# A change to a kernel

A Trainium2 kernel in raw Bass. Each change is traced through the code before it is run; then its result is given, and at the end why.

## The inputs

From the reference program:

~~~python
D_MODEL = 1024
BATCH = 1
SEQ = 512
DEPTH = 1
HEAD_DIM = 64
MIX_WIDTH = D_MODEL
DIFF_VDIM = 2 * HEAD_DIM
DIFF_HEADS = (MIX_WIDTH // 2) // DIFF_VDIM
SB_HEADS = (MIX_WIDTH // 2) // HEAD_DIM
DIFF_QK = DIFF_HEADS * 2 * HEAD_DIM
DIFF_V = DIFF_HEADS * DIFF_VDIM
SB_W = SB_HEADS * HEAD_DIM
IN_COLS = 2 * DIFF_QK + DIFF_V + 3 * SB_W
Q_BLOCK = 128
N_GROUPS = 4
EXPERTS_PER_GROUP = 8
TOP_K_IN_GROUP = 2
D_EXPERT = 256
N_MOD = 6
EPS = 1e-6
kernel_name = "hymba_diff_stickbreak_hmoe_block"
_drawn_inputs = setup_inputs
def setup_inputs(seed: int = 0) -> dict:
    key = jax.random.key(seed)
    ks = jax.random.split(key, 24)
    f32 = jnp.float32
    L, D, d = DEPTH, D_MODEL, HEAD_DIM
    G, E, F = N_GROUPS, EXPERTS_PER_GROUP, D_EXPERT
    nrm = lambda k, shape, s: jax.random.normal(k, shape, f32) * s
    return {
        "x": nrm(ks[0], (BATCH, SEQ, D), 1.0),
        "c": nrm(ks[1], (BATCH, D), 1.0),
        "w_ada": nrm(ks[2], (L, D, N_MOD * D), 0.5 * D ** -0.5),
        "b_ada": nrm(ks[3], (L, N_MOD * D), 0.02),
        "g_attn": 1.0 + nrm(ks[4], (L, D), 0.05),
        "w_in": nrm(ks[5], (L, D, IN_COLS), D ** -0.5),
        "q_norm_g": 1.0 + nrm(ks[6], (L, d), 0.05),
        "k_norm_g": 1.0 + nrm(ks[7], (L, d), 0.05),
        "lambda_q1": nrm(ks[8], (L, d), 0.1),
        "lambda_k1": nrm(ks[9], (L, d), 0.1),
        "lambda_q2": nrm(ks[10], (L, d), 0.1),
        "lambda_k2": nrm(ks[11], (L, d), 0.1),
        "diff_out_g": 1.0 + nrm(ks[12], (L, DIFF_VDIM), 0.05),
        "sb_out_g": 1.0 + nrm(ks[13], (L, d), 0.05),
        "w_out": nrm(ks[14], (L, MIX_WIDTH, D), MIX_WIDTH ** -0.5),
        "g_ffn": 1.0 + nrm(ks[15], (L, D), 0.05),
        "w_group": nrm(ks[16], (L, D, G), D ** -0.5),
        "b_group": nrm(ks[17], (L, G), 0.01),
        "w_erouter": nrm(ks[18], (L, G, D, E), D ** -0.5),
        "b_expert": nrm(ks[19], (L, G, E), 0.01),
        "w1": nrm(ks[20], (L, G, E, D, F), D ** -0.5),
        "w3": nrm(ks[21], (L, G, E, D, F), D ** -0.5),
        "w2": nrm(ks[22], (L, G, E, F, D), F ** -0.5),
    }
def setup_inputs(seed=0):
    import zlib
    import numpy as np
    out = dict(_drawn_inputs(seed))
    spreads = {}
    factors = {'g_attn': 3.439,
     'q_norm_g': 6.832,
     'k_norm_g': 7.317,
     'lambda_q1': 4.368,
     'lambda_k1': 8.0,
     'lambda_q2': 8.0,
     'diff_out_g': 5.338,
     'sb_out_g': 4.548,
     'g_ffn': 3.164,
     'b_group': 8.0,
     'b_expert': 8.0}
    for name, (base, spread) in spreads.items():
        noise = np.random.default_rng([zlib.crc32(name.encode()), seed]).standard_normal(out[name].shape)
        drawn = base * np.exp(spread * noise) if base else spread * noise
        out[name] = __import__('jax').numpy.asarray(drawn.astype(out[name].dtype))
    for name, factor in factors.items():
        out[name] = (out[name] * factor).astype(out[name].dtype)
    return out
~~~

## The kernel

This version passes the check below. Parts that the changes do not touch are left out, as marked.

~~~python
from contextlib import ExitStack
# ... lines 2 to 7 stand in the diff
ACT = mybir.ActivationFunctionType
X = mybir.AxisListType.X
P = 128
T = 512
D = 1024
NT = T // P
KD = D // P
HD = 64
DH = 4
# ... lines 17 to 19 left out
E = G * EG
# ... lines 21 to 24 left out
MAXOV = 2 * T // (C + 1)
NQ = E // 2
NQOV = (MAXOV + 1) // 2
# ... lines 28 to 34 left out
XT_BANK = (2, 3, 4, 5, 6, 7, 1, 2)
def plan_jobs():
    head = [("qk", n) for n in range(8)] + [("v", t, 0) for t in range(NT)] + [("gate", 0, 0), ("gate", 0, 1)]
    steps = {s: [] for s in range(20)}
    halves = [(job, part) for job in [("sq", n) for n in range(4)] + [("sk", n) for n in range(4)]
              + [("v", n, 1) for n in range(NT)] for part in range(2)]
    for s in range(16):
        for _ in range(2 if s < 8 else 1):
# ... lines 43 to 45 left out
    steps[9] += [(("gate", 1, 0), None), (("shift_router",), None)]
    steps[11].append((("gate", 1, 1), None))
    ended = {s: [job for job, part in steps[s] if part != 0] for s in range(20)}
    order = head + [job for s in range(20) for job in ended[s]]
    return head, steps, ended, {j: n for n, j in enumerate(order)}
# ... lines 51 to 55 left out
def plan_transposes():
# ... lines 57 to 61 left out
    return order, {w: n for n, w in enumerate(order)}
def plan_releases(job_no):
    freed, count = {}, [0, 0]
    for job, n in sorted(job_no.items(), key=lambda kv: kv[1]):
        if job[0] == "qk":
            freed[job] = ("qk", job[1] + 1)
# ... lines 68 to 71 left out
def hymba_block(nc, x, c, w_ada, b_ada, g_attn, w_in, q_norm_g, k_norm_g, lambda_q1, lambda_k1,
                lambda_q2, lambda_k2, diff_out_g, sb_out_g, w_out, g_ffn, w_group, b_group,
                w_erouter, b_expert, w1, w3, w2, out):
    head_jobs, step_parts, step_jobs, job_no = plan_jobs()
    job_at = {n: job for job, n in job_no.items()}
    T_order, T_no = plan_transposes()
    freed = plan_releases(job_no)
    xn_dram = nc.dram_tensor("xn_rows", (T, D), F32, kind="Internal").ap()
    y_dram = nc.dram_tensor("pair_rows", (2 * T, D), F32, kind="Internal").ap()
# ... lines 81 to 98 stand in the diff
        small = sb("small", [P, 296])
        router_row = sb("router_row", [1, 2, NR])
        tri_bf = sb("tri_bf", [P, P], BF16)
        ones_bf = sb("ones_bf", [P, P], BF16)
# ... lines 103 to 115 stand in the diff
        x2T = work[:, 2048:4096].rearrange("p (r k) -> p r k", r=2)
        onehot = work[:, 2048:3072].rearrange("p (c s) -> p c s", c=2 * NT)
        rows = work[:, 4096:6144].rearrange("p (r k) -> p r k", r=2)
        heT = work[:, 0:2048].rearrange("p (r k) -> p r k", r=2)
        ysb = work[:, 2048:4096].rearrange("p (r k) -> p r k", r=2)
        gact, ge_act = work[:, 6144:6144 + F], work[:, 6144 + F:6144 + 2 * F]
        rt = work[:, 6656:8192]
        geT = rt[:, 0:FC * P]
        hT_f = hT[:].rearrange("p a b -> p (a b)")
        qk_f = qkT[:].rearrange("p a b -> p (a b)")
        val_f = val[:].rearrange("p a b -> p (a b)")
        mix_f = mixT[:].rearrange("p a b -> p (a b)")
        slots = [
            (hT_f[:, 0:2048], hT_f[:, 2048:4096], stage[:, 2, 0:2048]),
            (qk_f[:, 0:2048], qk_f[:, 2048:4096], qk_f[:, 4096:6144]),
            (qk_f[:, 6144:8192], val_f[:, 0:2048], val_f[:, 2048:4096]),
            (stage[:, 0, 0:2048], stage[:, 0, 2048:4096], stage[:, 1, 0:2048]),
            (mix_f[:, 0:2048], mix_f[:, 2048:4096], stage[:, 1, 2048:4096]),
            (alibi[:].rearrange("p a b -> p (a b)"), obuf[:].rearrange("p a b -> p (a b)"), stage[:, 2, 2048:4096]),
        ]
# ... lines 136 to 143 stand in the diff
        def fin_pair(t):
            n = t * 2048
            return stage[:].rearrange("p a b -> p (a b)")[:, n:n + 2048].rearrange("p (k n) -> p k n", k=2)
        at = [0]
        def cols(n):
            at[0] += n
            return small[:, at[0] - n:at[0]]
# ... lines 151 to 153 left out
        mod = cols(32).rearrange("p (v k) -> p v k", v=4)
# ... lines 155 to 158 left out
        mx, nmx, lsum, rl = (cols(4).rearrange("p (r m) -> p r m", r=2) for _ in range(4))
# ... lines 160 to 167 left out
        banks = ctx.enter_context(nc.psum_tensor("banks", [P, 8, 512], F32))
        zps = [banks[:, 3 * r:3 * r + 3, :].rearrange("p b k -> p (b k)") for r in range(2)]
        x_in, c_in, params_in, gate_bias_in = sem("x_in"), sem("c_in"), sem("params_in"), sem("gate_bias_in")
        first_in = [sem(f"first_in{n}") for n in range(8)]
        mod_params_in = sem("mod_params_in")
        piece_in = [sem("piece_in0"), sem("piece_in1")]
        quarter_in = [sem("quarter_in0"), sem("quarter_in1")]
        scale_used = sem("scale_used")
        consts_ready, memset_ready = sem("consts_ready"), sem("memset_ready")
# ... lines 177 to 183 stand in the diff
        qk_act, qk_dve, v_ready = sem("qk_act"), sem("qk_dve"), sem("v_ready")
        alibi_ready, lam_ready = sem("alibi_ready"), sem("lam_ready")
        score_done, max_ready, exp_ready, prob_ready = (sem(n) for n in (
            "score_done", "max_ready", "exp_ready", "prob_ready"))
        T_done, probT_ready, pv_done = sem("T_done"), sem("probT_ready"), sem("pv_done")
        o_copied, o_sums, o_rstd, o_ready, oT_done, mix_ready = (sem(n) for n in (
            "o_copied", "o_sums", "o_rstd", "o_ready", "oT_done", "mix_ready"))
        z_done, ln_ready, soft_raw, soft_ready, tri_done, stick_raw, stick_ready, spv_done = (sem(n) for n in (
            "z_done", "ln_ready", "soft_raw", "soft_ready", "tri_done", "stick_raw", "stick_ready", "spv_done"))
        y_done, y_scaled, x2_ready = sem("y_done"), sem("y_scaled"), sem("x2_ready")
        xnb_ready, xn_stored, fT_done, x2T_ready, logits_done = (sem(n) for n in (
            "xnb_ready", "xn_stored", "fT_done", "x2T_ready", "logits_done"))
        wrA_ready, row_ready, gate_ready = sem("wrA_ready"), sem("row_ready"), sem("gate_ready")
        g_exp_in, g_exp, d_in, d_exp = sem("g_exp_in"), sem("g_exp"), sem("d_in"), sem("d_exp")
        masks_ready, rank_done, onehot_ready, table_done, table_ready = (sem(n) for n in (
            "masks_ready", "rank_done", "onehot_ready", "table_done", "table_ready"))
        plan_ready = sem("plan_ready")
        w1_in, w3_in, w2_in = ([sem(f"w{k}_in{n}") for n in range(R)] for k in (1, 3, 2))
        rows_in = [sem("rows_in0"), sem("rows_in1")]
        rows_zero = sem("rows_zero")
        eT_done, he_mul, heT_ready, h_done, silu_ready, ge_ready, geT_done, geT_ready, ye_done, ysb_ready = (
            sem(n) for n in ("eT_done", "he_mul", "heT_ready", "h_done", "silu_ready", "ge_ready", "geT_done",
                             "geT_ready", "ye_done", "ysb_ready"))
        y_stored = [sem("y_stored0"), sem("y_stored1")]
        pairs_in = [sem(f"pairs_in{n}") for n in range(NT)]
        fin_a, fin_b, fin_c, out_stored = sem("fin_a"), sem("fin_b"), sem("fin_c"), sem("out_stored")
        eps_ready, consts_dve, lam_exp = sem("eps_ready"), sem("consts_dve"), sem("lam_exp")
        act_chain, dve_chain, pool_chain = sem("act_chain"), sem("dve_chain"), sem("pool_chain")
# ... lines 212 to 221 left out
        def piece(n):
            w = stage[:, n % 2, :].rearrange("p (k n) -> p k n", k=KD if n < 6 else 4)
            return w, piece_in[n % 2], 16 * (n // 2 + 1)
        def quarter(v, i):
            n = 4 * (v - 2) + i
            w = stage[:, 2, (n % 2) * 2048:(n % 2 + 1) * 2048].rearrange("p (k n) -> p k n", k=2)
# ... lines 228 to 230 left out
        scale_w = [stage[:, 2, :].rearrange("p (k n) -> p k n", k=4),
                   stage[:, 1, :].rearrange("p (k n) -> p k n", k=4)]
# ... lines 233 to 242 left out
        for g in range(G):
            params.append((wr[:, :, G + g * EG:G + (g + 1) * EG], w_erouter[:, g].rearrange("l (p k) e -> (l p) k e", k=KD)))
        for n, v in enumerate((lambda_q1, lambda_k1, lambda_q2, lambda_k2)):
            params.append((lam_in[:, n, :], row(v)))
        for m in range(2):
            part = slice(m * HD, (m + 1) * HD)
            params.append((gqk[part, 0:1], q_norm_g.rearrange("l (p o) -> (l p) o", o=1)))
# ... lines 250 to 255 stand in the diff
        def _(sp):
            def ada_quarter(dst, v, i):
                sp.dma_start(dst[i // 2][:, 2 * (i % 2):2 * (i % 2) + 2, :],
                             ada_v[:, 2 * i:2 * i + 2, v * D:(v + 1) * D]).then_inc(first_in[4 * v + i], 16)
            sp.wait_ge(c_in, 16)
            for i in range(4):
                ada_quarter(shift_w, SHIFT_A, i)
# ... lines 263 to 265 left out
            for n in range(8):
                if n == 1:
                    sp.wait_ge(scale_used, KD)
                if n >= 2:
                    sp.wait_ge(job_done, job_no[IN_LAST[n - 2]] + 1)
                dst, arrived, _ = piece(n)
                src = in_v[:, :, n * 512:(n + 1) * 512] if n < 6 else out_v[:, 4 * (n - 6):4 * (n - 6) + 4, :]
                sp.dma_start(dst, src).then_inc(arrived, 16)
# ... lines 274 to 286 left out
            sp.wait_ge(job_done, job_no[("v", 3, 1)] + 1)
# ... lines 288 to 324 left out
        def _(pool):
            chain = [0]
            def link(ins):
                chain[0] += 1
                ins.then_inc(pool_chain, 1)
                pool.wait_ge(pool_chain, chain[0])
# ... lines 331 to 341 left out
            link(g.iota(ramp, pattern=[[-1, T]], base=3 * P, channel_multiplier=1))
            for h in range(DH):
                slope = 2.0 ** (-8.0 * (h + 1) / DH)
                link(g.tensor_scalar(alibi[:, h, :], ramp, -slope, None, ALU.mult))
                g.affine_select(out=alibi[:, h, :], in_=alibi[:, h, :], pattern=[[-1, T]], compare_op=ALU.is_ge,
                                fill=-1e30, base=3 * P, channel_multiplier=1).then_inc(alibi_ready, 1)
            link(g.iota(ramp[:, 0:P], pattern=[[1, P]], base=0, channel_multiplier=0))
            g.tensor_copy(slot_iota, ramp[:, 0:P]).then_inc(memset_ready, 1)
# ... lines 350 to 354 left out
            g.tensor_copy(rev, ints[:, 72:80]).then_inc(memset_ready, 1)
            link(g.iota(ints[:, 48:56], pattern=[[T, 2], [P, NT]], base=1, channel_multiplier=1))
            g.tensor_copy(pair_id, ints[:, 48:56]).then_inc(memset_ready, 1)
            for n, v in enumerate((GATE_A, GATE_F)):
                g.dma_start(gates[:, n, :], row(b_ada[:, v * D:(v + 1) * D])).then_inc(gate_bias_in, 16)
            for v in range(GATE_A, GATE_F + 1):
                for i in range(4):
# ... lines 362 to 367 stand in the diff
            def mask_tiles(v, r, ready):
                v0 = v[:, r, :]
                a = v0[:, 0:1024].rearrange("p (b k) -> p b k", b=2)[:, :, 0:P]
                g.affine_select(out=a, in_=a, pattern=[[0, 2], [1, P]], compare_op=ALU.is_gt, fill=0.0,
                                base=0, channel_multiplier=-1)
                a = v0[:, 896:1152].rearrange("p (b k) -> p b k", b=2)
# ... lines 374 to 382 left out
            for w in range(2 * NT - 1):
                pool.wait_ge(y_scaled, w + 1)
                xh = xr[:, w // 2, (w % 2) * 512:(w % 2) * 512 + 512]
                g.tensor_tensor(xh, xh, obuf[:, w % 2, :], ALU.add).then_inc(x2_ready, 1)
# ... lines 387 to 390 left out
            def gather(q, r):
                g.indirect_dma_start(rows[:, r, :], None, xn_dram,
                                     bass.IndirectOffsetOnAxis(ap=tables[:, 0, q:q + 1], axis=0),
                                     bounds_check=T - 1, oob_is_err=False).then_inc(rows_in[r], 16)
            def scatter(q, r):
                g.indirect_dma_start(y_dram, bass.IndirectOffsetOnAxis(ap=tables[:, 1, q:q + 1], axis=0),
                                     ysb[:, r, :], None,
                                     bounds_check=2 * T - 1, oob_is_err=False).then_inc(y_stored[r], 16)
# ... lines 399 to 417 left out
        def _(act):
            chain = [0]
            def link(ins):
                chain[0] += 1
                ins.then_inc(act_chain, 1)
                act.wait_ge(act_chain, chain[0])
# ... lines 424 to 429 left out
            for dst, src in params:
                act.dma_start(dst, src).then_inc(params_in, 16)
# ... lines 432 to 434 left out
            for t in range(NT):
                link(a.activation(hT_f[:, 0:D], xr[:, t, :], ACT.Square, accum_out=ssx[:, t:t + 1]))
            link(a.activation(rx, ssx, ACT.Ln, bias=eps, scale=1.0 / D))
            link(a.activation(rx, rx, ACT.Exp, scale=-0.5))
            for t in range(NT):
                a.activation(xn[:, t, :].rearrange("p (k j) -> p k j", k=KD),
# ... lines 441 to 457 stand in the diff
                    act.wait_ge(qk_dve, n - 1)
                link(a.activation(rqk[:, n % 2, :], banks[:, 2 + n % 2, :], ACT.Ln, bias=eps, scale=1.0 / HD))
                a.activation(rqk[:, n % 2, :], rqk[:, n % 2, :], ACT.Exp, scale=-0.5).then_inc(rqk_ready, 1)
            def job_evac(job):
                n = job_no[job]
                src = banks[:, n % 2, :]
                if job[0] == "v":
                    act.wait_ge(job_done, n + 1)
                    a.activation(val[:, job[1], job[2] * 512:job[2] * 512 + 512], src, ACT.Copy).then_inc(bank_free[n % 2], 1)
                elif job[0] == "sq":
                    act.wait_ge(job_done, n + 1)
                    a.activation(qkT[:, 8 + job[1], :], src, ACT.Copy, scale=HD ** -0.5).then_inc(bank_free[n % 2], 1)
                elif job[0] == "sk":
# ... lines 471 to 479 stand in the diff
            def exp_unit(u):
                h, i = u // NT, u % NT
                act.wait_ge(max_ready, u + 1)
                for m in range(2):
                    v = prob[:, u % 2, m, 0:(i + 1) * P]
                    ins = a.activation(v, v, ACT.Exp, bias=nmx[:, u % 2, m:m + 1], accum_out=lsum[:, u % 2, m:m + 1])
                ins.then_inc(exp_ready, 1)
            def probT_evac(u):
# ... lines 488 to 491 left out
                a.activation(probT[:, u % 2, 0:(i + 1) * P], banks[:, 6, 0:(i + 1) * P], ACT.Copy).then_inc(probT_ready, 1)
            def out_rstd(f):
                n = 4 if f < DH else 8
                act.wait_ge(o_sums, f + 1)
                link(a.activation(ro[:, f % 2, 0:n], sso[:, f % 2, 0:n], ACT.Ln, bias=eps, scale=n / 512.0))
                a.activation(ro[:, f % 2, 0:n], ro[:, f % 2, 0:n], ACT.Exp, scale=-0.5).then_inc(o_rstd, 1)
            def mix_evac(f):
                act.wait_ge(T_done, T_no[("fin", f)] + 1)
                if f == DH:
                    act.wait_ge(job_done, job_no[("gate", 1, 1)] + 1)
                a.activation(mixT[:, f, :], banks[:, 6, :], ACT.Copy,
                             scale=out_g[:, f // DH:f // DH + 1]).then_inc(mix_ready, 1)
            def softplus_parts(n):
# ... lines 505 to 509 left out
                link(a.activation(v, v, ACT.Exp, scale=-1.0))
                a.activation(v, v, ACT.Ln, bias=1.0).then_inc(ln_ready, 1)
# ... lines 512 to 539 left out
            for t in range(NT):
                act.wait_ge(x2_ready, 2 * t + 2)
                link(a.activation(obuf[:, 2:4, :].rearrange("p a b -> p (a b)"), xr[:, t, :], ACT.Square,
                                  accum_out=ss2[:, t:t + 1]))
                link(a.activation(r2[:, t:t + 1], ss2[:, t:t + 1], ACT.Ln, bias=eps, scale=1.0 / D))
                link(a.activation(r2[:, t:t + 1], r2[:, t:t + 1], ACT.Exp, scale=-0.5))
                if t >= 2:
                    act.wait_ge(xn_stored, 16 * t)
                a.activation(xnb[:, t % 2, :].rearrange("p (k j) -> p k j", k=KD),
                             xr[:, t, :].rearrange("p (j k) -> p k j", k=KD), ACT.Copy,
                             scale=r2[:, t:t + 1]).then_inc(xnb_ready, 1)
# ... lines 551 to 557 left out
            def gate_pair(n):
# ... lines 559 to 561 left out
                a.activation(geT, banks[:, 3, 0:FC * P], ACT.Copy).then_inc(geT_ready, 1)
# ... lines 563 to 569 left out
            for t in range(NT):
                act.wait_ge(pairs_in[t], 16)
                a.activation(fin_pair(t)[:, 1, :], fin_pair(t)[:, 1, :], ACT.Copy,
                             scale=wpair[:, 1, t:t + 1]).then_inc(fin_a, 1)
        @block.vector
        def _(dve):
            chain = [0]
            def link(ins):
                chain[0] += 1
                ins.then_inc(dve_chain, 1)
                dve.wait_ge(dve_chain, chain[0])
            v = nc.vector
            def accumulate(dst, src, k, first):
                s = cs[:, k:k + 1]
                if first:
                    return v.tensor_scalar(dst, src, s, None, ALU.mult)
                return v.scalar_tensor_tensor(out=dst, in0=src, scalar=s, in1=dst, op0=ALU.mult, op1=ALU.add)
# ... lines 587 to 597 left out
            v.memset(halves[0:HD, 0:HD], 1.0).then_inc(consts_dve, 1)
            v.memset(halves[HD:P, HD:P], 1.0).then_inc(consts_dve, 1)
# ... lines 600 to 602 left out
            def ada_quarter(vec, i):
                if i == 0 and vec in (2, 3):
                    dve.wait_ge(col_a, 1)
                if i == 0 and vec == 4:
                    dve.wait_ge(job_done, job_no[("gate", 0, 1)] + 1)
                if i == 0 and vec == 5:
                    dve.wait_ge(job_done, job_no[("col", 2)] + 1)
                n, src, arrived, value = quarter(vec, i)
                dve.wait_ge(arrived, value)
                link(accumulate(acc[:, vec % 2, :], src[:, 0, :], 2 * i, i == 0))
                accumulate(acc[:, vec % 2, :], src[:, 1, :], 2 * i + 1, False).then_inc(ada_used, 1)
                dve.wait_ge(ada_used, n + 1)
            dve.wait_ge(mod_params_in, 32)
            dve.wait_ge(col_a, 1)
            v.tensor_tensor(mod[:, 0, :], banks[:, 0, 0:8], b_col[:, 0, :], ALU.add)
            link(v.tensor_tensor(mod[:, 1, :], banks[:, 0, 8:16], b_col[:, 1, :], ALU.add))
# ... lines 619 to 631 stand in the diff
            link(v.tensor_scalar(gqk[:, 0:1], gqk[:, 0:1], HD ** -0.5, None, ALU.mult))
            link(v.tensor_scalar(out_g[:, 0:1], out_g[:, 0:1], 1.0 - LAMBDA_INIT, None, ALU.mult))
            dve.wait_ge(lam_exp, 1)
# ... lines 635 to 650 stand in the diff
                src = banks[:, n % 2, :]
                if job[0] == "gate":
                    dve.wait_ge(gate_bias_in, 32)
                    dve.wait_ge(job_done, n + 1)
                    dst = gates[:, job[1], job[2] * 512:job[2] * 512 + 512]
                    v.tensor_tensor(dst, src, dst, ALU.add).then_inc(bank_free[n % 2], 1)
                elif job[0] == "col":
                    dve.wait_ge(job_done, n + 1)
                    w = job[1]
                    v.tensor_tensor(mod[:, w, :], src[:, 0:8], b_col[:, w, :], ALU.add).then_inc(bank_free[n % 2], 1)
                    dve.wait_ge(bank_free[n % 2], freed[job][1])
                    if w == 3:
                        link(v.scalar_tensor_tensor(out=mod[:, 3, :], in0=mod[:, 3, :], scalar=1.0,
                                                    in1=g_col[:, 1, :], op0=ALU.add, op1=ALU.mult))
                        v.tensor_tensor(wrA[:], wr[:], mod[:, 3, :].unsqueeze(2).to_broadcast([P, KD, NR]),
                                        ALU.mult).then_inc(wrA_ready, 1)
                elif job[0] == "shift_router":
                    dve.wait_ge(job_done, n + 1)
                    v.tensor_tensor(router_row[0:1, 1, :], src[0:1, 0:NR], router_row[0:1, 0, :],
                                    ALU.add).then_inc(bank_free[n % 2], 1)
            for job in head_jobs:
                job_evac(job)
            def max_unit(u):
# ... lines 674 to 680 left out
                for m in range(2):
                    ins = v.tensor_tensor_reduce(out=prob[:, u % 2, m, 0:W], in0=banks[:, 2 + 2 * (u % 2) + m, 0:W],
                                                 in1=alibi[:, h, T - W:T], scale=1.0, scalar=-3e38,
                                                 op0=ALU.add, op1=ALU.max, accum_out=mx[:, u % 2, m:m + 1])
                link(ins)
                v.tensor_scalar(nmx[:, u % 2, :], mx[:, u % 2, :], -1.0, None, ALU.mult).then_inc(max_ready, 1)
            def combine_unit(u):
# ... lines 688 to 691 left out
                link(v.tensor_scalar(rl[:, u % 2, 1:2], rl[:, u % 2, 1:2], neglam, None, ALU.mult))
                p0, p1 = prob[:, u % 2, 0, 0:W], prob[:, u % 2, 1, 0:W]
                link(v.tensor_scalar(p1, p1, rl[:, u % 2, 1:2], None, ALU.mult))
                v.scalar_tensor_tensor(out=p0, in0=p0, scalar=rl[:, u % 2, 0:1], in1=p1,
                                       op0=ALU.mult, op1=ALU.add).then_inc(prob_ready, 1)
            def out_sums(f):
# ... lines 698 to 702 left out
                o = obuf[:, f % 2, :]
# ... lines 704 to 707 left out
                sq = obuf[:, 2 + f % 2, :]
                link(v.tensor_tensor(sq, o, o, ALU.mult))
                v.tensor_reduce(sso[:, f % 2, 0:n], sq.rearrange("p (g w) -> p g w", g=n), X,
                                ALU.add).then_inc(o_sums, 1)
            def out_scale(f):
# ... lines 713 to 715 left out
                v.tensor_tensor(obuf[:, 2 + f % 2, :].rearrange("p (g w) -> p g w", g=n),
                                obuf[:, f % 2, :].rearrange("p (g w) -> p g w", g=n),
                                ro[:, f % 2, 0:n].unsqueeze(2).to_broadcast([P, n, w]), ALU.mult).then_inc(o_ready, 1)
            def softplus(n):
                dve.wait_ge(ln_ready, n + 1)
                v.scalar_tensor_tensor(out=soft[:, n % 2, :], in0=zps[n % 2][:, 0:ZCOLS], scalar=0.0,
                                       in1=soft[:, n % 2, :], op0=ALU.max, op1=ALU.add).then_inc(soft_raw, 1)
# ... lines 723 to 748 left out
            for w in range(2 * NT):
# ... lines 750 to 754 left out
                v.tensor_tensor(obuf[:, w % 2, :], banks[:, w % 5, :], gates[:, 0, (w % 2) * 512:(w % 2) * 512 + 512],
                                ALU.mult).then_inc(y_scaled, 1)
# ... lines 757 to 761 left out
            v.tensor_tensor(xh, xh, obuf[:, (2 * NT - 1) % 2, :], ALU.add).then_inc(x2_ready, 1)
# ... lines 763 to 804 left out
            v.tensor_tensor(ge, lg[:, :, 0:G], b3(kmax, G), ALU.subtract).then_inc(g_exp_in, 1)
# ... lines 806 to 812 left out
            v.tensor_tensor(dlt, kmax, m1, ALU.subtract).then_inc(d_in, 1)
# ... lines 814 to 818 left out
            v.tensor_tensor(masks[:, 2, :, :], masks[:, 0, :, :], masks[:, 1, :, :], ALU.add).then_inc(masks_ready, 1)
# ... lines 820 to 851 left out
            v.tensor_tensor(hot_col, hot_col, pair_id.unsqueeze(2).to_broadcast([P, 2 * NT, NCOL]),
                            ALU.mult).then_inc(onehot_ready, 1)
# ... lines 854 to 861 left out
            v.tensor_tensor(tables[:, 0, :], found, free, ALU.add).then_inc(table_ready, 1)
            dve.wait_ge(table_ready, 1)
            over = rt[0:1, 0:2 * NQOV * E].rearrange("p (b e) -> p b e", e=E)
            nover = sel[0:1, 0, 0:2 * NQOV]
            link(v.tensor_tensor(over, incl[0:1, :].unsqueeze(1).to_broadcast([1, 2 * NQOV, E]),
                                 b_iota[0:1, :].unsqueeze(2).to_broadcast([1, 2 * NQOV, E]), ALU.is_le))
            link(v.tensor_reduce(nover, over, X, ALU.add))
            link(v.tensor_scalar(plan[0:1, 0:2 * NQOV], nover, float(E - 1), None, ALU.min))
            last = plan[0:1, 2 * NQOV:2 * NQOV + 1]
            link(v.tensor_scalar(last, incl[0:1, E - 1:E], 1.0, None, ALU.add))
            v.tensor_scalar(last, last, 1, None, ALU.logical_shift_right).then_inc(plan_ready, 1)
            dve.wait_ge(g_exp, 1)
            link(v.tensor_reduce(gsum, ge, X, ALU.add))
            link(v.reciprocal(ggate, gsum))
            dve.wait_ge(d_exp, 1)
            link(v.tensor_scalar(den, dlt, 1.0, None, ALU.add))
            link(v.reciprocal(den, den))
            link(v.tensor_tensor(wpair[:, 0, :], den, ggate, ALU.mult))
            link(v.tensor_tensor(wpair[:, 1, :], wpair[:, 0, :], dlt, ALU.mult))
            def modulate(n, r):
                dve.wait_ge(eT_done, n)
                dst = heT[:, r, :].rearrange("p (k t) -> p k t", k=KD)
                src = banks[:, 0:2, :].rearrange("p b (k t) -> p (b k) t", t=P)
                v.tensor_tensor(dst, src, mod[:, 3, :].unsqueeze(2).to_broadcast([P, KD, P]), ALU.mult).then_inc(he_mul, 1)
                dve.wait_ge(he_mul, n)
                v.tensor_tensor(dst, dst, mod[:, 2, :].unsqueeze(2).to_broadcast([P, KD, P]), ALU.add).then_inc(heT_ready, 1)
            def gated(n):
                dve.wait_ge(silu_ready, n)
                v.tensor_tensor(ge_act, gact, banks[:, 2, F:2 * F], ALU.mult).then_inc(ge_ready, 1)
            def y_evac(n, r):
                dve.wait_ge(ye_done, n)
                v.tensor_tensor(ysb[:, r, :], banks[:, 4 + 2 * r:6 + 2 * r, :].rearrange("p b k -> p (b k)"),
                                gates[:, 1, :], ALU.mult).then_inc(ysb_ready, 1)
# ... lines 895 to 917 left out
            for t in range(NT):
                dve.wait_ge(pairs_in[t], 16)
                v.scalar_tensor_tensor(out=xr[:, t, :], in0=fin_pair(t)[:, 0, :], scalar=wpair[:, 0, t:t + 1],
                                       in1=xr[:, t, :], op0=ALU.mult, op1=ALU.add).then_inc(fin_b, 1)
                dve.wait_ge(fin_b, t + 1)
                dve.wait_ge(fin_a, t + 1)
                v.tensor_tensor(xr[:, t, :], xr[:, t, :], fin_pair(t)[:, 1, :], ALU.add).then_inc(fin_c, 1)
        @block.tensor
        def _(pe):
            mm = nc.tensor.matmul
            pe.wait_ge(consts_ready, 4)
            pe.wait_ge(consts_dve, 5)
            def x_T(k):
                for t in range(NT):
                    ins = nc.tensor.transpose(banks[:, XT_BANK[k], t * P:(t + 1) * P], xn[:, t, k * P:(k + 1) * P], ident)
                ins.then_inc(xT_done, 1)
            def column_sums(v, used):
                pe.wait_ge(used, KD)
                for k in range(KD):
                    ins = mm(banks[:, 0, 8 * v + k:8 * v + k + 1],
                             acc[:, v, :].rearrange("p (j k) -> p k j", k=KD)[:, k, :], ones[:, 0:1],
                             start=(v + k == 0), stop=True, skip_group_check=True)
                return ins
            column_sums(0, shift_used)
            pe.wait_ge(xn_ready, NT)
# ... lines 943 to 952 stand in the diff
            def run(job, part=None):
                ks = range(KD) if part is None else range(part * KD // 2, (part + 1) * KD // 2)
                n = job_no[job]
                bank = banks[:, n % 2, :]
                if n >= 2 and part != 1:
                    wait_freed(job_at[n - 2])
                kind = job[0]
                if kind in ("qk", "sq", "sk"):
                    n_in, ch = {"qk": (job[1] // 4, job[1] % 4), "sq": (3, job[1]), "sk": (4, job[1])}[kind]
                    w, arrived, value = piece(n_in)
                    pe.wait_ge(arrived, value)
                    for k in ks:
                        ins = mm(bank, w[:, k, ch * P:(ch + 1) * P], hT[:, k, :], start=(k == 0), stop=(k == KD - 1))
                elif kind == "v":
                    w, arrived, value = piece(2 if job[2] == 0 else 5)
                    pe.wait_ge(arrived, value)
                    for k in ks:
                        ins = mm(bank, hT[:, k, job[1] * P:(job[1] + 1) * P], w[:, k, :], start=(k == 0), stop=(k == KD - 1))
                elif kind == "gate":
                    v = 2 if job[1] == 0 else 5
                    pe.wait_ge(ada_used, 4 * (v - 1))
                    ins = mm(bank, ones, acc[:, v % 2, job[2] * 512:job[2] * 512 + 512], start=True, stop=True)
                elif kind == "col":
                    v = job[1] + 1
                    pe.wait_ge(ada_used, 4 * (v - 1))
                    for k in range(KD):
                        ins = mm(bank[:, k:k + 1], acc[:, v % 2, :].rearrange("p (j k) -> p k j", k=KD)[:, k, :],
                                 ones[:, 0:1], start=(k == 0), stop=True, skip_group_check=True)
                elif kind == "shift_router":
                    wait_freed(("col", 2))
                    for k in range(KD):
                        ins = mm(bank[0:1, 0:NR], mod[:, 2, k:k + 1], wr[:, k, :], start=(k == 0), stop=(k == KD - 1))
                if part != 0:
                    ins.then_inc(job_done, 1)
            def qk_norm(n):
                pe.wait_ge(sq_ready, n + 1)
# ... lines 989 to 996 stand in the diff
                h, i = u // NT, u % NT
                W = (i + 1) * P
                if u == 0:
                    pe.wait_ge(qk_dve, 8)
                    pe.wait_ge(rqk_ready, 8)
                if u >= 2:
                    pe.wait_ge(max_ready, u - 1)
                for m in range(2):
                    q = qkT[m * HD:(m + 1) * HD, h, i * P:(i + 1) * P]
                    k = qkT[m * HD:(m + 1) * HD, 4 + h, 0:W]
                    ins = mm(banks[:, 2 + 2 * (u % 2) + m, 0:W], q, k, start=True, stop=True)
# ... lines 1008 to 1019 left out
            def pv(u):
# ... lines 1021 to 1027 left out
                for kb in range(i + 1):
                    ins = mm(banks[:, 7, i * P:(i + 1) * P], probT[:, u % 2, kb * P:(kb + 1) * P],
# ... lines 1030 to 1032 left out
            def fin_T(f):
                pe.wait_ge(o_ready, f + 1)
                T_free(T_no[("fin", f)])
                o = obuf[:, 2 + f % 2, :]
# ... lines 1037 to 1039 left out
            def stick_scores(n):
                pair, s = n // 2, n % 2
                if n == 0:
                    wait_freed(job_at[len(job_no) - 2])
                    wait_freed(job_at[len(job_no) - 1])
# ... lines 1045 to 1049 left out
                for kb in (0, 1, 3, 2):
                    W = T - kb * P
                    k = qkT[s * HD:(s + 1) * HD, 12 + pair, kb * P:(kb + 1) * P]
                    q = qkT[s * HD:(s + 1) * HD, 8 + pair, kb * P:T]
                    ins = mm(zps[n % 2][:, ZOFF[kb]:ZOFF[kb] + W], k, q, start=(kb != 3), stop=True,
                             skip_group_check=True)
                ins.then_inc(z_done, 1)
            def stick_sums(n):
                pe.wait_ge(soft_ready, n + 1)
                for kb in range(NT):
                    for j in range(kb, NT):
                        W = T - j * P
                        o = ZOFF[kb] + (j - kb) * P
                        ins = mm(zps[n % 2][:, o:o + W], negtri if j == kb else negones,
                                 soft[:, n % 2, ZOFF[j]:ZOFF[j] + W], start=False, stop=True, skip_group_check=True)
                ins.then_inc(tri_done, 1)
            def stick_pv(n):
# ... lines 1067 to 1070 left out
                for i in range(NT):
                    for kb in range(i + 1):
                        o = ZOFF[kb] + (i - kb) * P
                        ins = mm(banks[:, 7, i * P + s * HD:i * P + (s + 1) * HD], stick[:, n % 2, o:o + P],
# ... lines 1075 to 1077 left out
            def out_proj(w, ks=range(KD)):
                t, half = w // 2, w % 2
                if ks[0] == 0:
                    if w == 0:
                        for n in (6, 7):
                            _, arrived, value = piece(n)
                            pe.wait_ge(arrived, value)
# ... lines 1085 to 1172 left out
            def expert_T(n, arrived, r):
                pe.wait_ge(arrived[0], arrived[1])
# ... lines 1175 to 1180 left out
            def expert_h(n, place, value, r):
                pe.wait_ge(heT_ready, n)
                for up, arrived, ws in ((0, w1_in, w1s), (1, w3_in, w3s)):
                    pe.wait_ge(arrived[place], value)
# ... lines 1185 to 1195 left out
            def expert_y(n, n_free, place, value, r):
                pe.wait_ge(geT_ready, n)
                pe.wait_ge(w2_in[place], value)
# ... lines 1199 to 1249 left out
~~~

## The check

Each version is built for the chip and then run in the instruction-level simulator with its race detector on. The run must end, and the outputs must be finite and agree with the reference within bounds. A version can fail by a data race, a semaphore race, a deadlock, NaN or inf, wrong values, a read of memory that it has not written, or a refusal by the build. The simulator fills memory that was never written with NaN and refuses most reads of bytes that still belong to an earlier tile. The race detector takes semaphore waits and drains, with what follows from them, as order. Queue order serves between TensorE's matmuls and transposes, except in the row-tile case below; on another engine it does not order a compute instruction's write after an earlier compute instruction's read, whatever the distance. It also counts as data races, when nothing orders them, two engines on one PSUM bank and 32-partition quadrant, reads included; two matmuls from different row tiles of one tiling mode into one bank and quadrant; and two Pool instructions in which different Q7 cores both read or both write the same 16 partitions, the cores being counted from each operand's start partition. A wait on an engine's compute instruction covers its earlier compute instructions. Most reads of SBUF or PSUM bytes last written under another tensor's name are refused, padding included.

## Change 1, to the kernel above

~~~diff
--- before.py
+++ after.py
@@ -2,6 +2,7 @@
 import concourse.bass as bass
 from concourse import mybir
 F32 = mybir.dt.float32
+F32R = mybir.dt.float32r
 BF16 = mybir.dt.bfloat16
 I32 = mybir.dt.int32
 ALU = mybir.AluOpType
@@ -81,18 +82,24 @@
     with ExitStack() as ctx:
         def sb(name, shape, dt=F32):
             return ctx.enter_context(nc.sbuf_tensor(name, shape, dt))
+        placed = {}
+        def placed_sb(name, shape):
+            placed[name] = (nc.sbuf_base + 31) // 32 * 32
+            return sb(name, shape)
+        def rounded(name, shape, over, column=0):
+            return nc.alloc_sbuf_tensor_at(name, shape, F32R, offset=placed[over] + 4 * column)
         def sem(name):
             return ctx.enter_context(nc.semaphore(name))
         xr = sb("xr", [P, NT, D])
-        stage = sb("stage", [P, 3, 4096])
+        stage = placed_sb("stage", [P, 3, 4096])
         hT = sb("hT", [P, KD, T])
-        qkT = sb("qkT", [P, 16, T])
+        qkT = placed_sb("qkT", [P, 16, T])
         val = sb("val", [P, NT, 1024])
-        mixT = sb("mixT", [P, KD, T])
+        mixT = placed_sb("mixT", [P, KD, T])
         gates = sb("gates", [P, 2, D])
         alibi = sb("alibi", [P, DH, T])
-        work = sb("work", [P, 8192])
-        obuf = sb("obuf", [P, 4, T])
+        work = placed_sb("work", [P, 8192])
+        obuf = placed_sb("obuf", [P, 4, T])
         consts = sb("consts", [P, 6, P])
         wr = sb("wr", [P, KD, NR])
         wrA = sb("wrA", [P, KD, NR])
@@ -103,13 +110,19 @@
         tables = sb("tables", [P, 2, NCOL], I32)
         ints = sb("ints", [P, 96], I32)
         plan = sb("plan", [1, 2 * NQOV + 2], I32)
+        hT_hi = rounded("hT_hi", [P, KD, T], "qkT", 8 * T)
+        hT_lo_parts = [rounded("hT_lo0", [P, 4, T], "mixT"), rounded("hT_lo1", [P, 4, T], "obuf")]
+        w_hi = rounded("w_hi", [P, KD, 512], "work", 4096)
+        w_lo_parts = rounded("w_lo", [P, 2, 4096], "stage")
+        def hT_lo(k):
+            return hT_lo_parts[k // 4][:, k % 4, :]
         ident, negtri, negones, ones, halves, slot_iota = (consts[:, n, :] for n in range(6))
         acc = mixT[:, 4:8, :].rearrange("p (v a) t -> p v (a t)", v=2)
         xn = qkT[:, 0:8, :].rearrange("p (t a) c -> p t (a c)", t=NT)
         prob = work[:, 0:2048].rearrange("p (r m k) -> p r m k", r=2, m=2)
         probT = work[:, 2048:3072].rearrange("p (r k) -> p r k", r=2)
         sqb = work[:, 3072:4096].rearrange("p (r k) -> p r k", r=2)
-        rqk = work[:, 4096:5120].rearrange("p (r k) -> p r k", r=2)
+        rqk = work[:, 0:1024].rearrange("p (r k) -> p r k", r=2)
         soft = work[:, 3072:3072 + 2 * ZCOLS].rearrange("p (r k) -> p r k", r=2)
         stick = work[:, 5632:5632 + 2 * ZCOLS].rearrange("p (r k) -> p r k", r=2)
         xnb = work[:, 0:2048].rearrange("p (r k) -> p r k", r=2)
@@ -136,8 +149,8 @@
         w1s = [s[0].rearrange("p (k f) -> p k f", k=KD) for s in slots]
         w3s = [s[1].rearrange("p (k f) -> p k f", k=KD) for s in slots]
         w2s = [s[2].rearrange("p (f n) -> p f n", f=FC) for s in slots]
-        ramp = work[:, 7168:7680].bitcast(I32)
-        lam_in = work[:, 7936:8192].rearrange("p (v d) -> p v d", v=4)
+        ramp = work[:, 1280:1792].bitcast(I32)
+        lam_in = work[:, 1024:1280].rearrange("p (v d) -> p v d", v=4)
         masks = rt[:, 1200:1392].bitcast(BF16).rearrange("p (k t e) -> p k t e", k=3, t=NT)
         exp_g = rt[:, 1400:1416]
         exp_d = rt[:, 1416:1420]
@@ -177,7 +190,8 @@
         silu_c, shift_used, ada_used = sem("silu_c"), sem("shift_used"), sem("ada_used")
         col_a, mod_a = sem("col_a"), sem("mod_a")
         xn_ready, xT_done = sem("xn_ready"), sem("xT_done")
-        hT_act, hT_dve = sem("hT_act"), sem("hT_dve")
+        hT_raw, hT_hi_ready, hT_lo_dve, hT_lo_pool = (sem(n) for n in ("hT_raw", "hT_hi_ready", "hT_lo_dve", "hT_lo_pool"))
+        w_hi_ready, w_split_dve, w_split_pool = sem("w_hi_ready"), sem("w_split_dve"), sem("w_split_pool")
         job_done = sem("job_done")
         bank_free = [sem("bank_free0"), sem("bank_free1")]
         qk_raw, sq_ready, norm_done, rqk_ready = sem("qk_raw"), sem("sq_ready"), sem("norm_done"), sem("rqk_ready")
@@ -250,6 +264,12 @@
             params.append((gqk[part, 1:2], k_norm_g.rearrange("l (p o) -> (l p) o", o=1)))
             params.append((out_g[part, 1:2], sb_out_g.rearrange("l (p o) -> (l p) o", o=1)))
         N_PARAMS = len(params)
+        def split_chunk(n):
+            raw, arrived, value = piece(n // 4)
+            lo = w_lo_parts[:, (n // 4) % 2, :].rearrange("p (k n) -> p k n", k=KD)
+            part = slice((n % 4) * P, (n % 4 + 1) * P)
+            return raw[:, :, part], w_hi[:, :, part], lo[:, :, part], arrived, value
+        POOL_SPLITS = 3
         IN_LAST = {0: ("qk", 3), 1: ("qk", 7), 2: ("v", 3, 0), 3: ("sq", 3), 4: ("sk", 3), 5: ("v", 3, 1)}
         block = ctx.enter_context(nc.Block())
         @block.sync
@@ -362,6 +382,18 @@
                     n, dst, arrived, _ = quarter(v, i)
                     if n == 0:
                         pool.wait_ge(scale_used, KD // 2)
+                    if n == 2:
+                        for j in range(POOL_SPLITS):
+                            raw, hi, lo, arr, value = split_chunk(j)
+                            pool.wait_ge(arr, value)
+                            link(g.tensor_copy(hi, raw))
+                            g.tensor_tensor(lo, raw, hi.bitcast(F32), ALU.subtract).then_inc(w_split_pool, 1)
+                            if j == 0:
+                                for k in range(1, KD, 2):
+                                    pool.wait_ge(hT_raw, k + 1)
+                                    pool.wait_ge(hT_hi_ready, k + 1)
+                                    g.tensor_tensor(hT_lo(k), hT[:, k, :], hT_hi[:, k, :].bitcast(F32),
+                                                    ALU.subtract).then_inc(hT_lo_pool, 1)
                     if n >= 2:
                         pool.wait_ge(ada_used, n - 1)
                     g.dma_start(dst, ada_v[:, 2 * i:2 * i + 2, v * D:(v + 1) * D]).then_inc(arrived, 16)
@@ -441,17 +473,25 @@
                              xr[:, t, :].rearrange("p (j k) -> p k j", k=KD), ACT.Copy,
                              scale=rx[:, t:t + 1]).then_inc(xn_ready, 1)
             act.wait_ge(mod_a, 1)
-            for k in range(1, KD, 2):
+            for k in range(KD):
                 act.wait_ge(xT_done, k + 1)
                 a.activation(hT[:, k, :], banks[:, XT_BANK[k], :], ACT.Identity,
-                             bias=mod[:, 0, k:k + 1], scale=mod[:, 1, k:k + 1]).then_inc(hT_act, 1)
+                             bias=mod[:, 0, k:k + 1], scale=mod[:, 1, k:k + 1]).then_inc(hT_raw, 1)
+            def w_round(n):
+                raw, hi, _, arrived, value = split_chunk(n)
+                act.wait_ge(arrived, value)
+                if n >= 4:
+                    act.wait_ge(job_done, n - 3)
+                a.activation(hi, raw, ACT.Copy).then_inc(w_hi_ready, 1)
             act.wait_ge(lam_ready, 1)
             a.activation(lam[:, 2:4], lam[:, 0:2], ACT.Exp).then_inc(lam_exp, 1)
-            def qk_square(n):
-                act.wait_ge(qk_raw, n + 1)
+            def qk_evac(n):
+                act.wait_ge(job_done, n + 1)
                 if n >= 2:
                     act.wait_ge(norm_done, n - 1)
-                a.activation(sqb[:, n % 2, :], qkT[:, n, :], ACT.Square).then_inc(sq_ready, 1)
+                src = banks[:, job_no[("qk", n)] % 2, :]
+                a.activation(sqb[:, n % 2, :], src, ACT.Square).then_inc(sq_ready, 1)
+                a.activation(qkT[:, n, :], src, ACT.Copy).then_inc(qk_raw, 1)
             def qk_rstd(n):
                 act.wait_ge(norm_done, n + 1)
                 if n >= 2:
@@ -471,9 +511,11 @@
                     act.wait_ge(job_done, n + 1)
                     a.activation(qkT[:, 12 + job[1], :], src, ACT.Copy).then_inc(bank_free[n % 2], 1)
             for n in range(8):
-                qk_square(n)
+                w_round(n + POOL_SPLITS)
+                qk_evac(n)
                 if n >= 1:
                     qk_rstd(n - 1)
+            w_round(11)
             qk_rstd(7)
             for job in head_jobs:
                 job_evac(job)
@@ -619,13 +661,18 @@
             v.scalar_tensor_tensor(out=mod[:, 1, :], in0=mod[:, 1, :], scalar=1.0, in1=g_col[:, 0, :],
                                    op0=ALU.add, op1=ALU.mult).then_inc(mod_a, 1)
             dve.wait_ge(mod_a, 1)
-            for k in range(0, KD, 2):
+            for k in range(KD):
                 dve.wait_ge(xT_done, k + 1)
-                v.tensor_scalar(hT[:, k, :], banks[:, XT_BANK[k], :], mod[:, 1, k:k + 1], mod[:, 0, k:k + 1],
-                                ALU.mult, ALU.add).then_inc(hT_dve, 1)
+                v.tensor_scalar(hT_hi[:, k, :], banks[:, XT_BANK[k], :], mod[:, 1, k:k + 1], mod[:, 0, k:k + 1],
+                                ALU.mult, ALU.add).then_inc(hT_hi_ready, 1)
+                if k % 2 == 0:
+                    dve.wait_ge(hT_raw, k + 1)
+                    dve.wait_ge(hT_hi_ready, k + 1)
+                    v.tensor_tensor(hT_lo(k), hT[:, k, :], hT_hi[:, k, :].bitcast(F32),
+                                    ALU.subtract).then_inc(hT_lo_dve, 1)
             dve.wait_ge(params_in, 16 * N_PARAMS)
             for m in range(2):
-                ins = v.tensor_tensor_reduce(out=obuf[:, m, 0:HD], in0=lam_in[:, 2 * m, :], in1=lam_in[:, 2 * m + 1, :],
+                ins = v.tensor_tensor_reduce(out=work[:, 2048 + m * HD:2048 + (m + 1) * HD], in0=lam_in[:, 2 * m, :], in1=lam_in[:, 2 * m + 1, :],
                                              scale=1.0, scalar=0.0, op0=ALU.mult, op1=ALU.add,
                                              accum_out=lam[:, m:m + 1])
             ins.then_inc(lam_ready, 1)
@@ -635,16 +682,20 @@
             link(v.tensor_tensor(neglam, lam[:, 3:4], lam[:, 2:3], ALU.subtract))
             link(v.tensor_scalar(neglam, neglam, -LAMBDA_INIT, None, ALU.add))
             def qk_scale(n):
+                dve.wait_ge(qk_raw, n + 1)
                 dve.wait_ge(rqk_ready, n + 1)
                 v.scalar_tensor_tensor(out=qkT[:, n, :], in0=qkT[:, n, :], scalar=gqk[:, n // 4:n // 4 + 1],
                                        in1=rqk[:, n % 2, :], op0=ALU.mult, op1=ALU.mult).then_inc(qk_dve, 1)
+            def w_rest(n):
+                raw, hi, lo, _, _ = split_chunk(n)
+                dve.wait_ge(w_hi_ready, n - POOL_SPLITS + 1)
+                v.tensor_tensor(lo, raw, hi.bitcast(F32), ALU.subtract).then_inc(w_split_dve, 1)
             for n in range(8):
-                b = job_no[("qk", n)] % 2
-                dve.wait_ge(job_done, n + 1)
-                v.tensor_copy(qkT[:, n, :], banks[:, b, :]).then_inc(qk_raw, 1)
+                w_rest(n + POOL_SPLITS)
                 if n >= 1:
                     qk_scale(n - 1)
                 ada_quarter(GATE_A + n // 4, n % 4)
+            w_rest(11)
             qk_scale(7)
             def job_evac(job):
                 n = job_no[job]
@@ -943,10 +994,9 @@
             for k in range(KD - 1):
                 x_T(k)
             column_sums(1, scale_used).then_inc(col_a, 1)
-            pe.wait_ge(hT_dve, 1)
+            pe.wait_ge(hT_raw, 1)
+            pe.wait_ge(hT_hi_ready, 1)
             x_T(KD - 1)
-            pe.wait_ge(hT_act, KD // 2)
-            pe.wait_ge(hT_dve, KD // 2)
             def wait_freed(job):
                 which, value = freed[job]
                 pe.wait_ge(qk_raw if which == "qk" else bank_free[which], value)
@@ -989,8 +1039,35 @@
                 if n >= 2:
                     pe.wait_ge(rqk_ready, n - 1)
                 mm(banks[:, 2 + n % 2, :], halves, sqb[:, n % 2, :], start=True, stop=True).then_inc(norm_done, 1)
+            def run_split(job):
+                n = job_no[job]
+                bank = banks[:, n % 2, :]
+                if n >= 2:
+                    wait_freed(job_at[n - 2])
+                if n < POOL_SPLITS:
+                    pe.wait_ge(w_split_pool, n + 1)
+                else:
+                    pe.wait_ge(w_split_dve, (n if n < 8 else 11) - POOL_SPLITS + 1)
+                lo = w_lo_parts[:, (2 if n >= 8 else n // 4) % 2, :].rearrange("p (k n) -> p k n", k=KD)
+                for k in range(KD):
+                    if n == 0:
+                        pe.wait_ge(hT_lo_pool if k % 2 else hT_lo_dve, k // 2 + 1)
+                    if job[0] == "qk":
+                        part = slice((n % 4) * P, (n % 4 + 1) * P)
+                        products = [(w_hi[:, k, part], hT_hi[:, k, :]), (w_hi[:, k, part], hT_lo(k)),
+                                    (lo[:, k, part], hT_hi[:, k, :])]
+                    else:
+                        part = slice(job[1] * P, (job[1] + 1) * P)
+                        products = [(hT_hi[:, k, part], w_hi[:, k, :]), (hT_hi[:, k, part], lo[:, k, :]),
+                                    (hT_lo(k)[:, part], w_hi[:, k, :])]
+                    for m, (still, moving) in enumerate(products):
+                        ins = mm(bank, still, moving, start=(k + m == 0), stop=(k == KD - 1 and m == 2))
+                ins.then_inc(job_done, 1)
             for i, job in enumerate(head_jobs):
-                run(job)
+                if job[0] == "gate":
+                    run(job)
+                else:
+                    run_split(job)
                 if 1 <= i <= 8:
                     qk_norm(i - 1)
             def scores(u):
~~~

### Trace

1. The hunks in order.
- `F32R` is added.
- `placed_sb` records offsets; `rounded` allocates F32R tensors over `stage`, `qkT`, `mixT`, `work`, `obuf`.
- New aliases: `hT_hi` over `qkT` chunks 8..15; `hT_lo0` over `mixT` 0..3; `hT_lo1` over `obuf`; `w_hi` over `work` 4096..8191; `w_lo` over `stage` rows 0..1. `rqk` moves to `work` 0..1023.
- `ramp` moves to `work` 1280..1791, `lam_in` to 1024..1279.
- `hT_act`, `hT_dve` give way to seven new semaphores.
- `split_chunk`, `POOL_SPLITS = 3`.
- Pool: at `n == 2`, splits chunks 0..2 and writes `hT_lo` for odd k.
- ACT: the `hT` loop runs over all k of `banks[:, XT_BANK[k], :]`; `w_round`; `qk_evac` reads the job bank.
- ACT: `w_round(n + 3)`, `w_round(11)` in the loop.
- DVE: the loop runs over all k, writing `hT_hi` from the same banks; `hT_lo` for even k; the lambda scratch moves to `work` 2048.
- DVE: `qk_scale` waits `qk_raw`; `w_rest`; the PSUM copy goes.
- PE: waits before `x_T(7)` change; two `hT` waits go.
- PE: `run_split` replaces `run` for qk and head v jobs.

2. The transpose banks. `XT_BANK = (2, 3, 4, 5, 6, 7, 1, 2)`; `x_T(k)` raises `xT_done` to k+1. Before the change ACT took odd k (banks 3, 5, 7, 2) and DVE even k (banks 2, 4, 6, 1); the one shared bank, 2, was ordered through `pe.wait_ge(hT_dve, 1)`, then `x_T(7)`, then `xT_done` 8.
After the change ACT runs `act.wait_ge(mod_a, 1)`, then for k = 0 `act.wait_ge(xT_done, 1)` and `a.activation(hT[:, 0, :], banks[:, 2, :], ...)`. DVE increments `mod_a` itself, runs `dve.wait_ge(mod_a, 1)`, `dve.wait_ge(xT_done, 1)`, then `v.tensor_scalar(hT_hi[:, 0, :], banks[:, 2, :], ...)`. Both read all 128 partitions of bank 2.

3. Does anything order these two reads? On DVE, `dve.wait_ge(hT_raw, k + 1)` stands after the `tensor_scalar`, inside `if k % 2 == 0`, so for k = 0 it comes after the PSUM read. ACT has no wait on `hT_hi_ready` anywhere in its loop, and both hunks print their loops whole. `mod_a` precedes both reads and orders neither against the other. PE has issued `x_T(0..6)` ahead of `column_sums(1, ...)`, whose `col_a` feeds `mod_a`, so `xT_done` is 7 when `mod_a` fires and both engines are released by the same increment.
- k = 0, bank 2: ACT read and DVE read unordered.
- k = 1, bank 3: DVE has waited `hT_raw >= 1`, which covers ACT k = 0 only; the bank 3 reads are unordered.
- k = 4, bank 6: DVE's last wait was `hT_raw >= 3`; ACT's read needs 5.
- k = 7, bank 2: DVE has waited `hT_raw >= 7`; ACT's k = 7 read makes 8.
The Trainium skill's page "PSUM — Partial Sum Buffer" states that two different engines on one bank and quadrant collide, a ScalarE read against a VectorE read included. The check counts the same pair as a data race. All eight k carry it, on every schedule.

4. Bank 2 rewrite by `x_T(7)`. `pe.wait_ge(hT_raw, 1)` and `pe.wait_ge(hT_hi_ready, 1)` cover both k = 0 readers. Closed. Bank 1 (k = 6) is next written by job 1; job 0 waits `hT_lo_dve >= 4` at k = 6, which follows DVE's `hT_raw >= 7` and `hT_hi_ready >= 7`, so both readers are done. The removed `hT` waits are replaced by `hT_lo_pool >= 4` at k = 7, behind `hT_raw >= 8`.

5. Could the build refuse earlier? The aliases fit their hosts: `hT_hi` is 8·512·4 = 16384 B at offset 16384 of a 32768 B `qkT`; each `hT_lo` part is 8192 B; `w_hi` is 16384 B in the upper half of `work`; `w_lo` is 32768 B of 49152. No SBUF growth. Pool operands are all SBUF. In `run_split` both matmul operands are F32R, with outputs of 512 columns. Whether Pool, ACT and DVE may write float32r outputs, the Trainium skill does not say; that stays an open chance of refusal, as does the count of five more semaphores.

6. Names over shared bytes. `w_rest` computes `lo = raw - hi` with `lo` under `w_lo` on the very bytes of `raw` under `stage`. `raw` was last written by the DMA into `stage`, so the read is legal; each chunk is a separate 128-column part per k, read once as `raw` by the rounder and once by the subtractor. `run_split` then reads under `w_lo`. The next DMA into that row waits `job_done >= job_no[IN_LAST[n - 2]] + 1` and restores the name `stage`. `hT_hi` bytes are rewritten as `qkT[:, 8 + j]` by the sq/sk evacuations before `stick_scores` reads them. Later users of `work` 4096 onward, `mixT` 0..3 and `obuf` (`soft`, `stick`, `rows`, `out_sums`) have their first writes partly in lines left out.

7. `w_hi` reuse. Chunk n uses part n % 4. `w_round(4)` overwrites part 0 after `job_done >= 1`; `w_round(8)` after `>= 5`; `w_round(11)` after `>= 8`, job 7 being the last reader of part 3. The earlier subtractor read of `hi` is covered, since that job waited `w_split_pool` or `w_split_dve`. Counts: `w_round(3)` makes `w_hi_ready` 1 and `w_rest(3)` waits 3 − 3 + 1 = 1; job 3 waits `w_split_dve >= 1`; jobs 8..11 wait 11 − 3 + 1 = 9, the total of `w_rest(3..11)`. They agree.

8. A cycle? `w_round(8)` sits in ACT trip n = 5 and waits piece 2, whose DMA needs `job_done >= 4`; jobs 0..3 need only earlier trips. `w_round(n + 3)` waits `job_done >= n`, and job n − 1 needs `qk_raw >= n − 2`, produced in trip n − 3. Pool's split block waits `hT_raw` and `hT_hi_ready`, which need no later Pool work in the printed lines, and it ends before DVE's first `ada_quarter`. No cycle shows.

9. Remaining places. `qk_evac` has ACT alone on the job bank, and `qk_raw` on the Copy covers the Square. Its write of `qkT[:, n, :]` follows the transposes that read `xn` through `job_done`. `rqk` at `work` 0..1023 overlaps `prob` slot 0; `scores(0)` waits `qk_dve >= 8` before `max_unit` can write there, provided `max_unit` waits on `score_done` in lines left out. The lambda scratch at 2048..2175 is written long before `probT`.

10. Weighing. The unordered ACT and DVE reads of the transpose banks are certain, and bank 2 at k = 0 is met right after `mod_a`, ahead of any split matmul, aliased read or value comparison. A build refusal over float32r outputs or the count of semaphores could come earlier, and no printed line points to one. The forecast is a PSUM bank conflict reported as a data race.

Verdict before the run: it fails with a data race (chance of passing: 4 in 100).

### Result

The version failed with a data race.

~~~text
PsumBankConflict: PSUM bank conflict (core 0): DVE READ(banks) and the earlier Activation READ(banks) both use PSUM bank 2, partitions 0-31, and nothing orders them: the earlier instruction is Activation instruction #35 and engine DVE is only synchronized with Activation instructions through #34.
Prior Instruction I-732 : ACT Activation wait:S[xT_done]>=1 out=[dt.float32@hT_set:[[4096, 128], [1, 512]]] in=[dt.float32@banks_set+1024:[[4096, 128], [1, 512]], dt.float32@small_set+64:[[296, 128], [1, 1]], dt.float32@small_set+72:[[296, 128], [1, 1]], 0] func=ActivationFunctionType.Identity  update:S[hT_raw]++1
Current Instruction I-1248 : DVE TensorScalarPtr wait:S[xT_done]>=1 out=[dt.float32r@hT_hi_49_set:[[4096, 128], [1, 512]]] in=[dt.float32@banks_set+1024:[[4096, 128], [1, 512]], dt.float32@small_set+72:[[296, 128], [1, 1]], dt.float32@small_set+64:[[296, 128], [1, 1]]] op0=AluOpType.mult reverse0=False op1=AluOpType.add reverse1=False apply_transpose=False is_tensor_scalar_addr=False is_scalar_tensor_tensor=False is_tensor_tensor_scan=False negate_second_output=False  update:S[hT_hi_ready]++1
~~~

## Trying a fix

Step 3 of the trace found this fault: I-732, Activation instruction #35, is ACT's k = 0 read of bank 2, and I-1248 is DVE's. DVE's synchronization stops at #34. One repair is to separate the two readers for all eight k, so that `hT_raw` counts ACT's read before DVE reads.

~~~diff
--- before.py
+++ after.py
@@ -664,8 +664,8 @@
             for k in range(KD):
                 dve.wait_ge(xT_done, k + 1)
+                dve.wait_ge(hT_raw, k + 1)
                 v.tensor_scalar(hT_hi[:, k, :], banks[:, XT_BANK[k], :], mod[:, 1, k:k + 1], mod[:, 0, k:k + 1],
                                 ALU.mult, ALU.add).then_inc(hT_hi_ready, 1)
                 if k % 2 == 0:
-                    dve.wait_ge(hT_raw, k + 1)
                     dve.wait_ge(hT_hi_ready, k + 1)
                     v.tensor_tensor(hT_lo(k), hT[:, k, :], hT_hi[:, k, :].bitcast(F32),
~~~

Each DVE read now follows ACT's read of the same bank. ACT never waits on DVE in this loop except through `x_T(7)`, which needs only the two k = 0 reads, so no cycle arises. The later waits on `hT_hi_ready` and `hT_lo_dve` keep their counts, and no space is added. The remaining risk is a hidden fault: an early user of the moved `work` regions in left-out lines, or a rule on float32r matmuls or aliased names. Chance of passing: 77 in 100.

The patched version passed the check.

The run confirms that moving `dve.wait_ge(hT_raw, k + 1)` ahead of the PSUM read cures the fault for all eight k; on a chip the patched version was not run. It gives up the overlap of the two reads of one bank and, for the same k, VectorE's freedom to read before ScalarE; both evacuations stay. No other printed place needs mending.

## Why change 1 failed

The deciding rule is in the check's terms and in the Trainium skill's page "PSUM — Partial Sum Buffer": two engines must not use one bank and quadrant at once, two readers included. Before the change the engines took alternate k, and `pe.wait_ge(hT_dve, 1)` ahead of `x_T(KD - 1)` ordered the one bank they shared.

A chip is exposed too: both engines are released by the same `mod_a` increment, and that page reports an error status and mostly wrong data when such reads overlap on trn2. This kernel on a chip: not run.

The trace in hindsight. Step 3 decided it. Step 1 misplaces one call: `w_round(11)` stands after the ACT loop, whose trips make `w_round(3)` to `w_round(10)`; the counts in step 7 do not depend on it. One clause of step 8 is false: nothing makes Pool's split block end before VectorE's first `ada_quarter`, which follows `w_rest(3)` and waits on `col_a` and the first quarter's DMA, issued before that block. The block only stands ahead of Pool's own `pool.wait_ge(ada_used, n - 1)`, so the finding of no cycle holds. Step 10 overstates one point: Pool's read of `hi.bitcast(F32)` for chunk 0 has no printed wait on `mod_a`, so bank 2 is not shown to come ahead of every aliased read. The result settles step 5: the build accepted the float32r outputs and the five additional semaphores. Step 6 (first writes over the aliased bytes) and step 9 (the wait in `max_unit`) rested on left-out lines; the patched version keeps that code and the simulator raised nothing there, nor a deadlock against step 8. That pass says nothing about float32r behaviour on a chip: not run. The trace named no second fault, and none showed.

To carry over. When a PSUM evacuation split between ScalarE and VectorE is widened so that both cover every index, list the bank each engine reads per trip and look for a wait placed before the second engine's read. Reads by two different engines of one bank and quadrant need ordering, and a wait that follows the read gives none.
